# Rescheduling of the norm statistics and the split work at the start of the MLP phases (vector and scalar engines)

A Trainium2 kernel in raw Bass, reviewed for correctness before it was run.

## The reference

~~~python
import jax, jax.numpy as jnp
from jax import lax
import numpy as np
D_MODEL = 1024
BATCH = 1
SEQ = 512
DEPTH = 4
CHUNK = 64
N_MIXERS = 3
RMS_EPS = 1e-6
ROPE_THETA = 500000.0
NEG_INF = -1e30
D_FF = 4 * D_MODEL
MLA_HEADS = 8
MLA_NOPE = 128
MLA_ROPE = 64
MLA_V = 128
MLA_Q_LORA = 384
MLA_KV_LORA = 256
Q_BLOCK = 128
LRU_WIDTH = D_MODEL
LRU_BLOCKS = 8
LRU_BLOCK = LRU_WIDTH // LRU_BLOCKS
CONV_WIDTH = 4
LRU_C = 8.0
SWA_Q_HEADS = 16
SWA_KV_HEADS = 4
SWA_HEAD_DIM = D_MODEL // SWA_Q_HEADS
SWA_ROT_DIM = SWA_HEAD_DIM // 4
SWA_WINDOW = 128
SWA_WIN_CHUNKS = SWA_WINDOW // CHUNK
N_MLA_LAYERS = (DEPTH + 2) // 3
N_LRU_LAYERS = (DEPTH + 1) // 3
N_SWA_LAYERS = DEPTH // 3
kernel_name = 'hybrid_mla_rglru_swa_chunk_causal'
def _rmsnorm(x, g):
    xf = x.astype(jnp.float32)
    y = xf * lax.rsqrt(jnp.mean(xf * xf, axis=-1, keepdims=True) + RMS_EPS)
    return (y * g.astype(jnp.float32)).astype(x.dtype)
def _rope(x, positions, rot_dim):
    half = rot_dim // 2
    inv_freq = jnp.float32(ROPE_THETA) ** (-jnp.arange(half, dtype=jnp.float32) / half)
    ang = positions.astype(jnp.float32)[:, :, None, None] * inv_freq
    cos, sin = jnp.cos(ang), jnp.sin(ang)
    xr = x[..., :rot_dim].astype(jnp.float32)
    x1, x2 = xr[..., :half], xr[..., half:]
    rot = jnp.concatenate([x1 * cos - x2 * sin, x2 * cos + x1 * sin], axis=-1).astype(x.dtype)
    return jnp.concatenate([rot, x[..., rot_dim:]], axis=-1)
def _mla(h, positions, w_in, q_norm, kv_norm, w_uq, w_ukv, w_o):
    B, S, _ = h.shape
    proj = h @ w_in
    c_q, c_kv, k_rope = jnp.split(proj, [MLA_Q_LORA, MLA_Q_LORA + MLA_KV_LORA], axis=-1)
    q = (_rmsnorm(c_q, q_norm) @ w_uq).reshape(B, S, MLA_HEADS, MLA_NOPE + MLA_ROPE)
    q_nope = q[..., :MLA_NOPE]
    q_rope = _rope(q[..., MLA_NOPE:], positions, MLA_ROPE)
    kv = (_rmsnorm(c_kv, kv_norm) @ w_ukv).reshape(B, S, MLA_HEADS, MLA_NOPE + MLA_V)
    k_nope, v = kv[..., :MLA_NOPE], kv[..., MLA_NOPE:]
    k_rope = _rope(k_rope[:, :, None, :], positions, MLA_ROPE)[:, :, 0, :]
    scale = (MLA_NOPE + MLA_ROPE) ** -0.5
    chunk_id = jnp.arange(S) // CHUNK
    outs = []
    for s0 in range(0, S, Q_BLOCK):
        e = s0 + Q_BLOCK
        s = (jnp.einsum('bqhd,bkhd->bhqk', q_nope[:, s0:e], k_nope[:, :e])
             + jnp.einsum('bqhd,bkd->bhqk', q_rope[:, s0:e], k_rope[:, :e])).astype(jnp.float32) * scale
        mask = chunk_id[s0:e, None] >= chunk_id[None, :e]
        p = jax.nn.softmax(jnp.where(mask, s, NEG_INF), axis=-1).astype(v.dtype)
        outs.append(jnp.einsum('bhqk,bkhd->bqhd', p, v[:, :e]))
    o = jnp.concatenate(outs, axis=1).reshape(B, S, MLA_HEADS * MLA_V)
    return o @ w_o
def _lin_rec_combine(left, right):
    a1, b1 = left
    a2, b2 = right
    return (a1 * a2, a2 * b1 + b2)
def _rglru_block(h, w_in, conv_w, conv_b, w_rgate, b_rgate, w_igate, b_igate, lam, w_out):
    B, S, _ = h.shape
    gate_branch, xb = jnp.split(h @ w_in, 2, axis=-1)
    xp = jnp.pad(xb, ((0, 0), (CONV_WIDTH - 1, 0), (0, 0)))
    xc = conv_b
    for k in range(CONV_WIDTH):
        xc = xc + xp[:, k:k + S] * conv_w[k]
    xblk = xc.reshape(B, S, LRU_BLOCKS, LRU_BLOCK)
    r = jax.nn.sigmoid(jnp.einsum('bsnk,nkj->bsnj', xblk, w_rgate).reshape(B, S, LRU_WIDTH) + b_rgate)
    ig = jax.nn.sigmoid(jnp.einsum('bsnk,nkj->bsnj', xblk, w_igate).reshape(B, S, LRU_WIDTH) + b_igate)
    log_a = -LRU_C * r.astype(jnp.float32) * jax.nn.softplus(-lam.astype(jnp.float32))
    a = jnp.exp(log_a)
    u = jnp.sqrt(-jnp.expm1(2.0 * log_a)) * (ig * xc).astype(jnp.float32)
    _, hs = lax.associative_scan(_lin_rec_combine, (a, u), axis=1)
    y = jax.nn.gelu(gate_branch) * hs.astype(h.dtype)
    return y @ w_out
def _window_chunks(t):
    nc = t.shape[1]
    parts = [jnp.pad(t, ((0, 0), (o, 0), (0, 0), (0, 0), (0, 0)))[:, :nc]
             for o in range(SWA_WIN_CHUNKS - 1, -1, -1)]
    return jnp.concatenate(parts, axis=2)
def _swa(h, positions, w_in, b_in, sinks, w_o, b_o):
    B, S, _ = h.shape
    nc = S // CHUNK
    G = SWA_Q_HEADS // SWA_KV_HEADS
    qkv = h @ w_in + b_in
    q, k, v = jnp.split(qkv, [SWA_Q_HEADS * SWA_HEAD_DIM, (SWA_Q_HEADS + SWA_KV_HEADS) * SWA_HEAD_DIM], axis=-1)
    q = _rope(q.reshape(B, S, SWA_Q_HEADS, SWA_HEAD_DIM), positions, SWA_ROT_DIM)
    k = _rope(k.reshape(B, S, SWA_KV_HEADS, SWA_HEAD_DIM), positions, SWA_ROT_DIM)
    q = q.reshape(B, nc, CHUNK, SWA_KV_HEADS, G, SWA_HEAD_DIM)
    kw = _window_chunks(k.reshape(B, nc, CHUNK, SWA_KV_HEADS, SWA_HEAD_DIM))
    vw = _window_chunks(v.reshape(B, nc, CHUNK, SWA_KV_HEADS, SWA_HEAD_DIM))
    s = jnp.einsum('bcqhgd,bckhd->bchgqk', q, kw).astype(jnp.float32) * (SWA_HEAD_DIM ** -0.5)
    offs = jnp.repeat(jnp.arange(SWA_WIN_CHUNKS - 1, -1, -1), CHUNK)
    valid = jnp.arange(nc)[:, None] >= offs[None, :]
    s = jnp.where(valid[None, :, None, None, None, :], s, NEG_INF)
    sink = jnp.broadcast_to(sinks.astype(jnp.float32).reshape(SWA_KV_HEADS, G)[None, None, :, :, None, None],
                            s.shape[:-1] + (1,))
    p = jax.nn.softmax(jnp.concatenate([s, sink], axis=-1), axis=-1)[..., :-1].astype(vw.dtype)
    o = jnp.einsum('bchgqk,bckhd->bcqhgd', p, vw).reshape(B, S, SWA_Q_HEADS * SWA_HEAD_DIM)
    return o @ w_o + b_o
def _squared_relu_mlp(h, w1, w2):
    return jnp.square(jax.nn.relu(h @ w1)) @ w2
def setup_inputs(seed: int = 0) -> dict:
    key = jax.random.key(seed)
    ks = jax.random.split(key, 28)
    f32 = jnp.float32
    def nrm(k, shape, fan_in):
        return jax.random.normal(k, shape, f32) * (fan_in ** -0.5)
    def gain(k, shape):
        return 1.0 + 0.02 * jax.random.normal(k, shape, f32)
    def small(k, shape):
        return 0.01 * jax.random.normal(k, shape, f32)
    x = jax.random.normal(ks[0], (BATCH, SEQ, D_MODEL), f32)
    offset = jax.random.randint(ks[1], (BATCH, 1), 0, 128, dtype=jnp.int32) * CHUNK
    positions = (offset + jnp.arange(SEQ, dtype=jnp.int32)[None, :]).astype(jnp.int32)
    u = jax.random.uniform(ks[19], (N_LRU_LAYERS, LRU_WIDTH), f32, minval=0.9, maxval=0.999)
    pa = u ** (1.0 / LRU_C)
    lru_lambda = jnp.log(pa) - jnp.log1p(-pa)
    return {
        'x': x,
        'positions': positions,
        'norm_mix': gain(ks[2], (DEPTH, D_MODEL)),
        'norm_mlp': gain(ks[3], (DEPTH, D_MODEL)),
        'norm_final': gain(ks[4], (D_MODEL,)),
        'mla_w_in': nrm(ks[5], (N_MLA_LAYERS, D_MODEL, MLA_Q_LORA + MLA_KV_LORA + MLA_ROPE), D_MODEL),
        'mla_q_norm': gain(ks[6], (N_MLA_LAYERS, MLA_Q_LORA)),
        'mla_kv_norm': gain(ks[7], (N_MLA_LAYERS, MLA_KV_LORA)),
        'mla_w_uq': nrm(ks[8], (N_MLA_LAYERS, MLA_Q_LORA, MLA_HEADS * (MLA_NOPE + MLA_ROPE)), MLA_Q_LORA),
        'mla_w_ukv': nrm(ks[9], (N_MLA_LAYERS, MLA_KV_LORA, MLA_HEADS * (MLA_NOPE + MLA_V)), MLA_KV_LORA),
        'mla_w_o': nrm(ks[10], (N_MLA_LAYERS, MLA_HEADS * MLA_V, D_MODEL), MLA_HEADS * MLA_V),
        'lru_w_in': nrm(ks[11], (N_LRU_LAYERS, D_MODEL, 2 * LRU_WIDTH), D_MODEL),
        'lru_conv_w': nrm(ks[12], (N_LRU_LAYERS, CONV_WIDTH, LRU_WIDTH), CONV_WIDTH),
        'lru_conv_b': small(ks[13], (N_LRU_LAYERS, LRU_WIDTH)),
        'lru_w_rgate': nrm(ks[14], (N_LRU_LAYERS, LRU_BLOCKS, LRU_BLOCK, LRU_BLOCK), LRU_BLOCK),
        'lru_b_rgate': small(ks[15], (N_LRU_LAYERS, LRU_WIDTH)),
        'lru_w_igate': nrm(ks[16], (N_LRU_LAYERS, LRU_BLOCKS, LRU_BLOCK, LRU_BLOCK), LRU_BLOCK),
        'lru_b_igate': small(ks[17], (N_LRU_LAYERS, LRU_WIDTH)),
        'lru_lambda': lru_lambda,
        'lru_w_out': nrm(ks[18], (N_LRU_LAYERS, LRU_WIDTH, D_MODEL), LRU_WIDTH),
        'swa_w_in': nrm(ks[20], (N_SWA_LAYERS, D_MODEL, (SWA_Q_HEADS + 2 * SWA_KV_HEADS) * SWA_HEAD_DIM), D_MODEL),
        'swa_b_in': small(ks[21], (N_SWA_LAYERS, (SWA_Q_HEADS + 2 * SWA_KV_HEADS) * SWA_HEAD_DIM)),
        'swa_sinks': 0.5 * jax.random.normal(ks[22], (N_SWA_LAYERS, SWA_Q_HEADS), f32),
        'swa_w_o': nrm(ks[23], (N_SWA_LAYERS, SWA_Q_HEADS * SWA_HEAD_DIM, D_MODEL), SWA_Q_HEADS * SWA_HEAD_DIM),
        'swa_b_o': small(ks[24], (N_SWA_LAYERS, D_MODEL)),
        'mlp_w1': nrm(ks[25], (DEPTH, D_MODEL, D_FF), D_MODEL),
        'mlp_w2': nrm(ks[26], (DEPTH, D_FF, D_MODEL), D_FF),
    }
def reference(x, positions, norm_mix, norm_mlp, norm_final,
              mla_w_in, mla_q_norm, mla_kv_norm, mla_w_uq, mla_w_ukv, mla_w_o,
              lru_w_in, lru_conv_w, lru_conv_b, lru_w_rgate, lru_b_rgate, lru_w_igate, lru_b_igate,
              lru_lambda, lru_w_out,
              swa_w_in, swa_b_in, swa_sinks, swa_w_o, swa_b_o,
              mlp_w1, mlp_w2):
    for i in range(DEPTH):
        kind, j = i % N_MIXERS, i // N_MIXERS
        h = _rmsnorm(x, norm_mix[i])
        if kind == 0:
            y = _mla(h, positions, mla_w_in[j], mla_q_norm[j], mla_kv_norm[j],
                     mla_w_uq[j], mla_w_ukv[j], mla_w_o[j])
        elif kind == 1:
            y = _rglru_block(h, lru_w_in[j], lru_conv_w[j], lru_conv_b[j], lru_w_rgate[j], lru_b_rgate[j],
                             lru_w_igate[j], lru_b_igate[j], lru_lambda[j], lru_w_out[j])
        else:
            y = _swa(h, positions, swa_w_in[j], swa_b_in[j], swa_sinks[j], swa_w_o[j], swa_b_o[j])
        x = x + y
        x = x + _squared_relu_mlp(_rmsnorm(x, norm_mlp[i]), mlp_w1[i], mlp_w2[i])
    return _rmsnorm(x, norm_final)
_drawn_inputs = setup_inputs
def setup_inputs(seed=0):
    import zlib
    import numpy as np
    out = dict(_drawn_inputs(seed))
    spreads = {}
    factors = {'norm_mix': 2.971,
     'norm_final': 8.149,
     'mla_q_norm': 8.0,
     'mla_kv_norm': 8.0,
     'lru_conv_b': 2.93,
     'lru_b_rgate': 8.0,
     'lru_b_igate': 8.0,
     'swa_b_in': 8.0,
     'swa_sinks': 64.0,
     'swa_b_o': 8.0}
    for name, (base, spread) in spreads.items():
        noise = np.random.default_rng([zlib.crc32(name.encode()), seed]).standard_normal(out[name].shape)
        drawn = base * np.exp(spread * noise) if base else spread * noise
        out[name] = __import__('jax').numpy.asarray(drawn.astype(out[name].dtype))
    for name, factor in factors.items():
        out[name] = (out[name] * factor).astype(out[name].dtype)
    return out
~~~

## The kernel before

This version passed the check below.

Parts that the change does not touch are left out, as marked.

~~~python
from contextlib import ExitStack
import numpy as np
import concourse.bass as bass
from concourse import mybir
ALU = mybir.AluOpType
ACT = mybir.ActivationFunctionType
AX = mybir.AxisListType
F32 = mybir.dt.float32
F32R = mybir.dt.float32r
I32 = mybir.dt.int32
P = 128
D = 1024
T = 512
KC = D // P
F = 4 * D
DEPTH = 4
EPS = 1e-6
NEG = -1e30
CHUNK = 64
TURN = 6.283185
ROUND = 1.5 * 2.0 ** 23
H = 8
NOPE = 128
ROPE = 64
VD = 128
QL = 384
KVL = 256
SCALE = (NOPE + ROPE) ** -0.5
PAIRS = H // 2
QB = T // P
SW_H = 16
SW_G = 4
SW_D = 64
LRU_OUT = [(g, kp) for half in range(2) for g in range(2) for kp in (2 * half, 2 * half + 1)]
SLOTS = 4
UNIT = 3 * 2 * (NOPE + ROPE)
PAIR = 2 * T
SLICE = 1024
SLICES = F // SLICE
ARENA = 12816
BLOCK = 2 * T
HALF = T // 2
S_OFF = {3: 0, 2: 512, 1: 896, 0: 1152}
T_OFF = {0: 0, 1: 512, 2: 896, 3: 1152}
ATT = 1280
W_ATT = 2 * T
COLS = {}
# ... lines 48 to 53 left out
NCOLS = _at
C_IDENT, C_PERM = 0, 128
C_MASK = C_PERM + 2 * 128
C_FREQ = C_MASK
C_SIGN = C_FREQ + 2
C_BLOCK = C_SIGN + 2
C_PICK = C_BLOCK + QB
NCONST = C_PICK + 2 * 128
# ... lines 62 to 97 left out
def weight_plan():
# ... lines 99 to 151 left out
    def swa():
# ... lines 153 to 155 left out
        square("swa_o", 0, 2)
    for phase, (kind, i) in enumerate(PHASES):
        raw_starts.append(len(raws))
        {"mla": lambda: mla(i), "lru": lru, "swa": swa, "mlp": lambda: mlp(i), "final": lambda: None}[kind]()
# ... lines 160 to 169 left out
EXTRA = 2
LOADS = {"mla_in_tail": 2, "mla_uq": 4}
PHASES = [("mla", 0), ("mlp", 0), ("lru", 0), ("mlp", 1), ("swa", 0), ("mlp", 2), ("mla", 1), ("mlp", 3),
# ... lines 173 to 183 left out
def trunk(nc, A):
    raws, ops, raw_starts = weight_plan()
    with ExitStack() as ctx:
        def sb(name, shape, dt=F32):
            return ctx.enter_context(nc.sbuf_tensor(name, shape, dt))
        def sem(name):
            return ctx.enter_context(nc.semaphore(name))
        psum = ctx.enter_context(nc.psum_tensor("psum", [P, 4 * PAIR], F32))
        x = sb("x", [P, KC * T])
        h_hi, h_lo = sb("h_hi", [P, KC * T], F32R), sb("h_lo", [P, KC * T], F32R)
        with nc.sbuf_tensor("u_hi_f32", [P, KC * T], F32) as u_hi_f32:
            pass
        u_hi = sb("u_hi", [P, KC * T], F32R)
        with nc.sbuf_tensor("u_lo_f32", [P, KC * T], F32) as u_lo_f32:
# ... lines 198 to 202 left out
        with nc.sbuf_tensor("sq", [P, 2 * T], F32) as sq:
# ... lines 204 to 206 left out
        with nc.sbuf_tensor("var", [P, T], F32) as var:
            pass
        diag_hi = sb("diag_hi", [P, T], F32R)
        with nc.sbuf_tensor("root", [P, T], F32) as root:
# ... lines 211 to 220 left out
        with nc.sbuf_tensor("arena", [P, ARENA], F32) as arena:
# ... lines 222 to 274 left out
        QUERY_AREA = [3, 2] + 6 * [0]
        SCORES_AREA = 5 * [1] + 3 * [2]
# ... lines 277 to 290 left out
        HALVES = (slice(0, T), slice(T, D))
# ... lines 292 to 393 left out
        HI = [chunk(h_hi, k) for k in range(KC)]
        LO = [chunk(h_lo, k) for k in range(KC)]
        BLOCK_HI = [block_chunk(h_hi, k) for k in range(KC)]
        BLOCK_LO = [block_chunk(h_lo, k) for k in range(KC)]
        UHI = [chunk(u_hi, k) for k in range(KC)]
        ULO = [chunk(u_lo, k) for k in range(KC)]
        OHI, OLO = HI[4:] + UHI[:4], LO[4:] + ULO[:4]
        KHI, KLO = HI[:4], LO[:4]
        ROPE_Q = [UHI[5], UHI[6], UHI[7], ULO[5]]
        ROPE_KHI, ROPE_KLO = ULO[6], ULO[7]
        def gains(n):
            if n + 1 < len(PHASES) - 1:
                layer, is_mlp = divmod(n + 1, 2)
                return lambda k: ("norm_mlp" if is_mlp else "norm_mix", 8 * layer + k)
        def before_rotary(n):
            return n + 1 < len(PHASES) and PHASES[n + 1][0] in ("swa", "mla")
        block = ctx.enter_context(nc.Block())
        TURN_ROWS = 2 * QB * 4, 2 * QB * 4
# ... lines 412 to 414 left out
        WARM = 12
# ... lines 416 to 420 left out
        def _(sp):
# ... lines 422 to 444 left out
            def load():
# ... lines 446 to 451 left out
                if u[0] == "mla_in_tail":
# ... lines 453 to 456 left out
                    sp.dma_start(to[:, :, 192:256], src[:, :, 128:192]).then_inc(landed, 16)
                elif u[0] == "mla_uq":
                    to = to.rearrange("p (a n) -> p a n", a=3)
                    for hh in range(2):
# ... lines 461 to 477 left out
            for p in range(1, 4):
# ... lines 479 to 481 left out
                if p == 1:
                    for part in (slice(0, C_FREQ), slice(C_PICK, NCONST)):
                        sp.dma_start(const[:, part], A["const"][:, part]).then_inc(const_loaded, 16)
            for n, (kind, i) in enumerate(PHASES):
                end = raw_starts[n + 1]
                if kind == "swa":
                    sp.dma_start(swa_m["bv"], A["swa_bv"].partition_broadcast(P)).then_inc(extra_loaded, 16)
                    sp.dma_start(swa_m["sinks"], A["swa_sinks"].partition_broadcast(P)).then_inc(extra_loaded, 16)
                if kind == "mlp":
                    load_until(end - 8)
                    if before_rotary(n):
                        load_positions(sp, pos_loaded)
                    if n + 2 == len(PHASES):
                        sp.dma_start(norm_row, A["norm_row"].partition_broadcast(P)).then_inc(norm_row_loaded, 16)
                load_until(end)
# ... lines 497 to 505 left out
        def _(pe):
# ... lines 507 to 686 left out
            def turn_x(b):
# ... lines 688 to 690 left out
                if b == 0:
                    pe.wait_ge(x_ready, 4 * (SLICES * sum(k == "mlp" for k, _ in PHASES) - 1))
                for k in range(KC):
                    mm = nc.tensor.transpose(area(a)[:, k * P:(k + 1) * P], chunk(x, k)[:, b * P:(b + 1) * P], ident)
                mm.then_inc(x_turned, 1)
            def down_by_rows():
                claim(0)
                for kp in range(4):
                    if kp == 1:
                        turn_x(0)
                        turn_x(1)
                    elif kp == 3:
                        turn_x(2)
                        turn_x(3)
# ... lines 705 to 1173 left out
            pe.wait_ge(ones_rounded, 1)
            for n, (kind, i) in enumerate(PHASES):
                if kind == "mla":
                    mla(i)
                elif kind == "mlp":
                    mlp(i, last=n + 2 == len(PHASES))
                elif kind == "lru":
                    lru()
                elif kind == "swa":
                    swa()
                passed.append(dict(c.n))
        @block.vector
        def _(dve):
# ... lines 1187 to 1196 left out
            def split(n):
                for _ in range(n):
# ... lines 1199 to 1210 left out
                                                      exact(high[:, :, ropes]), ALU.subtract)
                    else:
                        ins = nc.vector.tensor_tensor(w_lo[:, to], tile, exact(w_hi[:, to]), ALU.subtract)
                    ins.then_inc(w_ready, 1)
                    c.add("unit")
                    if op.role == "A11":
                        a21, = op.others
                        dve.wait_ge(w_loaded[a21.slot], a21.landed)
                        nc.vector.tensor_tensor(tile, tile, raw_tile(a21), ALU.add).then_inc(sums_made, 1)
                    elif op.role == "A11+A21":
                        a22, _ = op.others
                        dve.wait_ge(w_loaded[a22.slot], a22.landed)
                        nc.vector.tensor_tensor(tile, tile, raw_tile(a22), ALU.add).then_inc(sums_made, 1)
                    elif op.role == "A11+A21+A22":
                        a22, a21 = op.others
                        nc.vector.tensor_tensor(raw_tile(a21), raw_tile(a21), raw_tile(a22), ALU.add
                                                ).then_inc(sums_made, 1)
                    elif op.role == "A21+A22":
                        b, a = op.others
                        nc.vector.tensor_tensor(raw_tile(b), raw_tile(b), raw_tile(a), ALU.add).then_inc(sums_made, 1)
            def sum_ready():
                c.add("psum_done")
                dve.wait_ge(psum_done, c.now("psum_done"))
            def units_passed(n):
                c.add("tensor_unit", n)
                dve.wait_ge(unit_done, c.now("tensor_unit"))
            def prepare(p, gain, blocks=False):
                for k in (2 * p, 2 * p + 1):
                    c.add("h")
                    c.add("squares")
                    dve.wait_ge(h_hi_done, c.now("h"))
                    high, low, rows = ((BLOCK_HI[k], BLOCK_LO[k], two(chunk(x, k))) if blocks
                                       else (HI[k], LO[k], chunk(x, k)))
                    nc.vector.scalar_tensor_tensor(out=low, in0=rows, scalar=col(*gain(k)),
                                                   in1=exact(high), op0=ALU.mult, op1=ALU.subtract
                                                   ).then_inc(h_ready, 1)
            def newton(out, r, v, t, scale=1.0):
                link(nc.vector.tensor_tensor(t, r, r, ALU.mult))
                link(nc.vector.tensor_tensor(t, t, v, ALU.mult))
                link(nc.vector.tensor_scalar(t, t, -0.5 * scale, 1.5 * scale, ALU.mult, ALU.add))
                link(nc.vector.tensor_tensor(out, r, t, ALU.mult))
            def root_ready():
                c.add("root")
                dve.wait_ge(root_done, c.now("root"))
            def sums_lo():
                c.add("sums")
                dve.wait_ge(sums_hi_done, c.now("sums"))
                nc.vector.tensor_tensor(ssq_lo, ssq[:, :], exact(ssq_hi), ALU.subtract).then_inc(sums_lo_done, 1)
            def norm_rows():
                sum_ready()
                root_ready()
                free(nc.vector.tensor_scalar(var[:, :], bank(2), 1.0 / D, EPS, ALU.mult, ALU.add), 2)
                link(nc.vector.reciprocal(root[:, :], root[:, :]))
                newton(rstd[:, :], root[:, :], var[:, :], rstd2[:, :])
            def norm_var():
                sum_ready()
                root_ready()
                link(nc.vector.tensor_scalar(var[:, :], bank(3, 1), 1.0 / D, EPS, ALU.mult, ALU.add))
            def norm_scale():
                link(nc.vector.reciprocal(root[:, :], root[:, :]))
                newton(rstd[:, :], root[:, :], var[:, :], rstd2[:, :])
                link(nc.vector.tensor_tensor(rstd2[:, :], rstd[:, :], rstd[:, :], ALU.mult))
            def by_tokens(to, row):
                dve.wait_ge(const_loaded, 32)
                blocks = var[:, :].rearrange("p (b n) -> p b n", b=QB)
                link(nc.vector.tensor_tensor(blocks, row[:, :].rearrange("p (b n) -> p b n", b=QB),
                                             ident.unsqueeze(1).to_broadcast([P, QB, P]), ALU.mult))
                link(nc.vector.tensor_reduce(to, blocks, AX.X, ALU.add))
            scales_hi, scales_lo = scales_r[:, 0:QB], scales_r[:, QB:2 * QB]
            def high_part(t):
                link(nc.vector.tensor_copy(scales_hi, t))
                return scales_hi
            def diagonal(to, t, ready):
                nc.vector.tensor_tensor(to[:, :].rearrange("p (b n) -> p b n", b=QB),
                                        ident.unsqueeze(1).to_broadcast([P, QB, P]),
                                        exact(t).unsqueeze(2).to_broadcast([P, QB, P]), ALU.mult).then_inc(ready, 1)
            def norm_columns(out, a, n, inner=False, scale=1.0, spread=True):
                sum_ready()
                if inner:
                    free(nc.vector.scalar_tensor_tensor(out=var4, in0=bank(a)[:, 0:QB], scalar=1.0 / n, in1=rstd2_4,
                                                        op0=ALU.mult, op1=ALU.mult), a)
                else:
                    free(nc.vector.tensor_scalar(var4, bank(a)[:, 0:QB], 1.0 / n, None, ALU.mult), a)
                dve.wait_ge(area_free[a], c.now(f"area{a}"))
                nc.vector.tensor_scalar(var4, var4, EPS, None, ALU.add).then_inc(var_ready, 1)
                root_ready()
                link(nc.vector.reciprocal(root4, root4))
                newton(out, root4, var4, step4, scale)
                if inner:
                    link(nc.vector.tensor_tensor(out, out, rstd4, ALU.mult))
                if not spread:
                    return
                dve.wait_ge(const_loaded, 32)
                diagonal(diag_hi, high_part(out), diag_hi_ready)
                link(nc.vector.tensor_tensor(scales_lo, out, exact(scales_hi), ALU.subtract))
                diagonal(diag_lo, scales_lo, diag_lo_ready)
                if not inner:
                    link(nc.vector.tensor_tensor(rstd2_4, rstd4, rstd4, ALU.mult))
            def spread_in(to, a=2):
                sum_ready()
                free(nc.vector.tensor_copy(to, bank(a)), a)
                dve.wait_ge(area_free[a], c.now(f"area{a}"))
            def squares_of(q):
                c.add(f"area{q}")
                dve.wait_ge(area_free[q], c.now(f"area{q}"))
                r = chunk(mlp_m["relu"], 2 * q, 2)
                nc.vector.tensor_tensor(r, r, r, ALU.mult).then_inc(squared, 1)
            def low_of_squares(q):
                c.add("u_hi")
                dve.wait_ge(u_hi_done, c.now("u_hi"))
                nc.vector.tensor_tensor(chunk(u_lo, 2 * q, 2), chunk(mlp_m["relu"], 2 * q, 2),
                                        exact(chunk(u_hi, 2 * q, 2)), ALU.subtract).then_inc(u_ready, 1)
            def add_scaled(g):
                for q in range(2):
                    a = 2 * g + q
                    if q == 0:
# ... lines 1327 to 1335 left out
            def add_rows(g, b):
                if g == 1:
                    dve.wait_ge(last_bank, b + 1)
                elif b == 0:
                    sum_ready()
                elif b == 2:
                    units_passed(4)
                if g == 0:
# ... lines 1344 to 1347 left out
            def rows_down():
# ... lines 1349 to 1355 left out
                dve.wait_ge(norm_row_loaded, 16)
                dve.wait_ge(x_ready, 4 * (SLICES * sum(k == "mlp" for k, _ in PHASES) - 1))
                dve.wait_ge(u_ready, jobs["last u"])
                for b in range(QB):
                    dve.wait_ge(rows_added, b + 1)
                    nc.vector.tensor_tensor(out_rows[b][:, HALVES[0]], rows[b][:, HALVES[0]], norm_row[:, HALVES[0]],
                                            ALU.mult).then_inc(rows_weighted, 1)
                dve.wait_ge(rows_squared, QB)
                link(nc.vector.tensor_scalar(first_var, row_sums[:, 0:QB], 1.0 / D, EPS, ALU.mult, ALU.add))
                c.add("tensor_unit", 4)
                for a, n in enumerate((1, 1, 3, 3)):
                    c.add(f"area{a}", n)
            def turned_lo(to, source):
                c.add("turned_hi")
                dve.wait_ge(turned_hi_done, c.now("turned_hi"))
                nc.vector.tensor_tensor(by_chunk(to[1]), source, exact(by_chunk(to[0])), ALU.subtract
                                        ).then_inc(turned_ready, 1)
            def product_passed():
                c.add("tensor_unit")
                dve.wait_ge(unit_done, c.now("tensor_unit"))
            def u_lo_of(g, j):
                c.add("u_hi")
                dve.wait_ge(u_hi_done, c.now("u_hi"))
                block = (first_tokens, other_tokens)[j]
                nc.vector.tensor_tensor(tokens_of(u_lo, g, j), by_chunk(block), exact(tokens_of(u_hi, g, j)),
                                        ALU.subtract).then_inc(u_ready, 1)
            def seven_products(g):
                xy, own = (0, 1) if g == 0 else (2, 3)
                r = c.now("rounds")
                c.add("rounds")
                c.add("tensor_unit", 3)
                split(1)
                if r % 7 == 0:
                    nc.vector.tensor_tensor(b21, b21, b11, ALU.add).then_inc(turned_made, 1)
                split(1)
                if r % 7 == 0:
                    turned_lo(T4, b21)
                elif g == 1:
                    u_lo_of(0, 1)
                split(1)
                product_passed()
                dve.wait_ge(c_copied, 3 * r + 1)
                nc.vector.tensor_tensor(c11, bank(xy, 1), c11, ALU.add).then_inc(c_added, 1)
                split(1)
                product_passed()
                dve.wait_ge(c_copied, 3 * r + 3)
                nc.vector.tensor_tensor(c22, c22, bank(xy, 0), ALU.subtract).then_inc(c_added, 1)
                split(1)
                product_passed()
                free(nc.vector.tensor_tensor(c21, bank(own, 0), c21, ALU.subtract), own)
                split(1)
                u_lo_of(g, 0)
                c.add("tensor_unit")
                split(1)
                c.add(f"area{xy}")
            def mlp(gain):
                c.add("gained", 4)
                dve.wait_ge(gained_done, c.now("gained"))
                nc.vector.tensor_tensor(b11, b11, b12, ALU.subtract).then_inc(turned_made, 1)
                c.add("gained", 4)
                dve.wait_ge(gained_done, c.now("gained"))
                nc.vector.tensor_tensor(b12, b12, b22, ALU.subtract).then_inc(turned_made, 1)
                split(1)
                turned_lo(T1, b11)
                sums_lo()
                turned_lo(T3, b12)
                nc.vector.scalar_tensor_tensor(out=b11, in0=b11, scalar=-1.0, in1=b22, op0=ALU.mult,
                                               op1=ALU.subtract).then_inc(turned_made, 1)
                split(1)
                turned_lo(T2, b11)
                squares_of(0)
                split(1)
                low_of_squares(0)
                norm_var()
                squares_of(1)
                split(1)
                low_of_squares(1)
                c.add("psum_done")
                c.add("tensor_unit", 4)
                for s in range(SLICES):
                    if s:
                        seven_products(0)
                    seven_products(1)
                    u_lo_of(1, 1)
                    if s == 0:
                        norm_scale()
                    if s + 1 == SLICES:
                        break
                    split(4)
                    add_scaled(0)
                    split(4)
                    add_scaled(1)
                if not gain:
                    rows_down()
                    return
                split(4)
                for g in range(2):
                    add_scaled(g)
                    prepare(2 * g, gain)
                    prepare(2 * g + 1, gain)
                    split(3 if g == 0 else 1)
            def add_product(gain, bias=None, units=(4, 4)):
                for g in range(2):
                    for q in range(2):
                        a = 2 * g + q
                        if q == 0:
                            sum_ready()
                        else:
                            units_passed(units[g])
                        if bias is None:
                            free(nc.vector.tensor_tensor(chunk(x, 2 * a, 2), chunk(x, 2 * a, 2), area(a), ALU.add), a)
                        else:
                            for b in range(2):
                                k = 2 * a + b
                                add = nc.vector.scalar_tensor_tensor(out=chunk(x, k), in0=bank(a, b),
                                                                     scalar=col(bias, k), in1=chunk(x, k),
                                                                     op0=ALU.add, op1=ALU.add)
                            free(add, a)
                    prepare(2 * g, gain, blocks=True)
                    prepare(2 * g + 1, gain, blocks=True)
                    split(3 if g == 0 else 1)
            def rotate(rows, swapped, a, scratch, wide=False):
                f = two if wide else (lambda t: t)
                tab = (lambda t: twice(t[:, :])) if wide else (lambda t: t[:, :])
                free(nc.vector.tensor_tensor(f(scratch), f(swapped), tab(sin), ALU.mult), a)
                link(nc.vector.tensor_tensor(f(rows), f(rows), tab(cos), ALU.mult))
                if not wide:
                    link(nc.vector.tensor_tensor(rows, rows, scratch, ALU.add))
            kraw = swa_m["p"][:, 0:PAIR]
            nmax = small[:, 0:16]
# ... lines 1486 to 1493 left out
            def mla(j, gain):
                if j:
                    sums_lo()
                    split(2)
                    norm_rows()
# ... lines 1499 to 1549 left out
                def latent_scales():
# ... lines 1551 to 1556 left out
                    nc.vector.tensor_scalar(var8, var8, EPS, None, ALU.add).then_inc(var_ready, 1)
                    root_ready()
                    link(nc.vector.reciprocal(root8, root8))
                    newton(scale8, root8, var8, step8)
# ... lines 1561 to 1694 left out
            def lru(gain):
                m = lru_m
                sums_lo()
                split(2)
                norm_rows()
# ... lines 1700 to 1703 left out
                def fill_pads(g):
                    for k in range(4 * g, 4 * g + 4):
                        if k == 0:
                            sum_ready()
                        elif k == 2:
                            units_passed(4)
                        elif k == 4:
                            dve.wait_ge(xc_done, 4)
                            sum_ready()
                        elif k == 6:
                            units_passed(4)
                        a = (0, 1, 3, 2)[k // 2]
# ... lines 1716 to 1815 left out
            def swa(gain):
                m = swa_m
                scratch = m["rot"]
                sums_lo()
                split(2)
                norm_rows()
# ... lines 1822 to 1913 left out
            def final():
                for b in range(QB):
# ... lines 1916 to 1918 left out
                    nc.vector.scalar_tensor_tensor(out=var4[:, one], in0=row_sums[:, QB + b:QB + b + 1], scalar=1.0 / D,
                                                   in1=first_var[:, one], op0=ALU.mult, op1=ALU.add
                                                   ).then_inc(var_ready, 1)
                    root_ready()
                    link(nc.vector.reciprocal(root4[:, one], root4[:, one]))
                    link(nc.vector.tensor_tensor(step4[:, one], root4[:, one], root4[:, one], ALU.mult))
# ... lines 1925 to 1961 left out
            add_squares(3)
            for n, (kind, i) in enumerate(PHASES):
                if kind == "final":
                    final()
# ... lines 1966 to 1970 left out
        def _(act):
# ... lines 1972 to 2010 left out
            def prepare(p, gain, ready, blocks=False):
# ... lines 2012 to 2024 left out
                if p == 3:
                    c.add("squares_added", 7)
            def sums_hi():
                act.wait_ge(squares_added, c.now("squares_added"))
                nc.scalar.activation(ssq_hi, ssq[:, :], ACT.Copy).then_inc(sums_hi_done, 1)
            def norm_root(sums=bank(2)):
                sum_ready()
                nc.scalar.activation(root[:, :], sums, ACT.Sqrt, bias=eps_col, scale=1.0 / D).then_inc(root_done, 1)
# ... lines 2033 to 2038 left out
                c.add("psum_done")
            def relu_of(q):
                if q == 0:
                    act.wait_ge(psum_done, c.now("psum_done") + 2)
                else:
                    units_passed(4)
                nc.scalar.activation(chunk(mlp_m["relu"], 2 * q, 2), area(q), ACT.Relu).then_inc(area_free[q], 1)
            def high_of_squares(q):
                c.add("squared")
                act.wait_ge(squared, c.now("squared"))
                nc.scalar.activation(chunk(u_hi, 2 * q, 2), chunk(mlp_m["relu"], 2 * q, 2), ACT.Copy
                                     ).then_inc(u_hi_done, 1)
            def down_passed():
                c.add("psum_done")
                c.add("tensor_unit", 4)
                c.add("x_ready", 2)
            def rows_down():
                def x_rows(b):
                    act.wait_ge(x_turned, b + 1)
                    nc.scalar.activation(rows[b], area(2 + b % 2), ACT.Copy).then_inc(area_free[2 + b % 2], 1)
                split(1)
                x_rows(0)
                x_rows(1)
                split(2)
                x_rows(2)
                x_rows(3)
                split(1)
                for b in range(QB):
                    square_rows(0, b)
                c.add("psum_done")
                c.add("tensor_unit", 8)
            def square_rows(g, b):
                one = QB * g + b
                act.wait_ge(rows_added, one + 1)
                nc.scalar.activation(chunk(x, one), rows[b][:, HALVES[g]], ACT.Square,
                                     accum_out=row_sums[:, one:one + 1]).then_inc(rows_squared, 1)
            def turned_hi(to, source):
                c.add("turned")
                act.wait_ge(turned_made, c.now("turned"))
                nc.scalar.activation(by_chunk(to[0]), source, ACT.Copy).then_inc(turned_hi_done, 1)
            def product_passed():
                c.add("tensor_unit")
                act.wait_ge(unit_done, c.now("tensor_unit"))
            def u_hi_of(g, j):
                block = (first_tokens, other_tokens)[j]
                link(nc.scalar.activation(block, block, ACT.Square))
                nc.scalar.activation(tokens_of(u_hi, g, j), by_chunk(block), ACT.Copy).then_inc(u_hi_done, 1)
            def seven_products(g):
                xy, own = (0, 1) if g == 0 else (2, 3)
                r = c.now("rounds")
                c.add("rounds")
                product_passed()
                act.wait_ge(u_ready, c.now("u_ready") - 1)
                nc.scalar.activation(c11, bank(xy, 0), ACT.Copy).then_inc(c_copied, 1)
                split(1)
                if r % 7 == 0:
                    turned_hi(T4, b21)
                elif g == 1:
                    u_hi_of(0, 1)
                split(1)
                product_passed()
                product_passed()
                nc.scalar.activation(c21, bank(xy, 0), ACT.Copy).then_inc(c_copied, 1)
                act.wait_ge(u_ready, c.now("u_ready"))
                need(act, x_ready, c.now("x_ready"))
                nc.scalar.activation(c22, bank(own, 0), ACT.Copy).then_inc(c_copied, 1)
                split(1)
                c.add("tensor_unit", 3)
                split(2)
                act.wait_ge(c_added, 2 * r + 2)
                link(nc.scalar.activation(c22, c22, ACT.Relu))
                split(1)
                act.wait_ge(area_free[own], jobs["round", r][1])
                link(nc.scalar.activation(first_tokens, first_tokens, ACT.Relu))
                u_hi_of(g, 0)
                product_passed()
                nc.scalar.activation(c12, bank(xy, 0), ACT.Relu).then_inc(area_free[xy], 1)
                split(1)
                act.wait_ge(area_free[xy], jobs["round", r][0])
                c.add("u_ready", 2)
            def half_gained(n, ks):
                for k in ks:
                    half = first_half if k < 4 else other_half
                    nc.scalar.activation(chunk(half, k % 4), chunk(x, k), ACT.Copy, scale=col(*gains(n)(k))
                                         ).then_inc(gained_done, 1)
            def mlp(n, gain):
                half_gained(n - 1, range(4 if PHASES[n - 1][0] == "mla" else 0, KC))
                split(1)
                turned_hi(T1, b11)
                sums_hi()
                turned_hi(T3, b12)
                split(1)
                turned_hi(T2, b11)
                relu_of(0)
                split(1)
                high_of_squares(0)
                relu_of(1)
                norm_root(bank(3, 1))
                c.add("psum_done")
                split(1)
                high_of_squares(1)
                c.add("u_ready", 2)
                for s in range(SLICES):
                    if s:
                        seven_products(0)
                    seven_products(1)
                    u_hi_of(1, 1)
                    if s + 1 == SLICES:
                        break
                    split(4)
                    down_passed()
                    split(4)
                    down_passed()
                if not gain:
                    rows_down()
                    return
                split(4)
                for g in range(2):
                    down_passed()
                    def ready(p):
                        act.wait_ge(x_ready, c.now("x_ready") - 1 + p % 2)
                    prepare(2 * g, gain, ready)
                    prepare(2 * g + 1, gain, ready)
                    split(3 if g == 0 else 1)
                    if g == 0 and before_rotary(n):
                        tables_from_turns(1 if PHASES[n + 1][0] == "swa" else 0)
            def after_mixer(n, gain):
                def ready(p):
                    act.wait_ge(area_free[p], passed[n][f"area{p}"])
                for g in range(2):
                    c.add("psum_done")
                    c.add("tensor_unit", 4)
                    prepare(2 * g, gain, ready, blocks=True)
                    prepare(2 * g + 1, gain, ready, blocks=True)
                    split(3 if g == 0 else 1)
                    if g == 0 and PHASES[n][0] == "mla":
                        half_gained(n, range(4))
            def rotary_tables(which, a=3):
                sum_ready()
                sign = const[:, C_SIGN + which:C_SIGN + which + 1]
                nc.scalar.activation(sin[:, :], bank(a, 0), ACT.Sin, scale=sign)
                nc.scalar.activation(cos[:, :], bank(a, 1), ACT.Sin, scale=TURN).then_inc(area_free[a], 1)
            def tables_from_turns(which):
                c.add("turns_spread", 16 * TURN_ROWS[which])
                act.wait_ge(turns_spread, c.now("turns_spread"))
                sign = const[:, C_SIGN + which:C_SIGN + which + 1]
                nc.scalar.activation(sin[:, :], tab_m["wide_sin"], ACT.Sin, scale=sign)
                nc.scalar.activation(cos[:, :], tab_m["wide_cos"], ACT.Sin, scale=TURN).then_inc(tables_ready, 1)
            def head_hi(o_hi):
                sum_ready()
                nc.scalar.activation(o_hi, bank(3, 1), ACT.Copy).then_inc(o_hi_done, 1)
            def mla(n, j, gain):
                if j:
                    sums_hi()
                    split(2)
                    norm_root()
                    split(2)
                else:
# ... lines 2197 to 2347 left out
            def lru(n, gain):
                m = lru_m
                sums_hi()
                e, s = small[:, 8:16], small[:, 0:8]
                link(nc.scalar.activation(s, col("lambda", 0, 8), ACT.Abs))
                nc.scalar.activation(e, s, ACT.Exp, scale=-1.0).then_inc(lam_exp, 1)
                split(2)
                norm_root()
                split(2)
                def first_tap(k):
# ... lines 2358 to 2451 left out
            def swa(n, gain):
                m = swa_m
                sums_hi()
                split(2)
                norm_root()
                split(2)
                def done(*name):
# ... lines 2459 to 2535 left out
            c.add("squares_added", 7)
            for n, (kind, i) in enumerate(PHASES):
                if kind == "final":
                    for b in range(QB):
# ... lines 2540 to 2553 left out
        def _(pool):
# ... lines 2555 to 2630 left out
            c.add("added", KC - 1)
            for n, (kind, i) in enumerate(PHASES):
                if kind == "mla":
                    c.add("squares")
# ... lines 2635 to 2658 left out
                if kind == "mlp" and before_rotary(n):
                    angles(1 if PHASES[n + 1][0] == "swa" else 0)
                if n + 2 < len(PHASES):
                    squares_of_x()
_OUT = (1, T, D)
def kernel(**inputs):
# ... lines 2665 to 2689 left out
    A = {k[3:]: nc.dram_tensor(k, v.shape, _mybir.dt.from_np(v.dtype), kind="ExternalInput").ap()
         for k, v in arrays.items()}
    A["out"] = nc.dram_tensor("out", (T, D), _mybir.dt.float32, kind="ExternalOutput").ap()
# ... lines 2693 to 2697 left out
~~~

## The change

The change takes the RMS-norm statistics off the critical start of each MLP phase. The sums of squares are rounded as soon as the first half of x is scaled (after an "mla" phase, once the second half is scaled too), and the vector engine reads the variance without waiting for the square root. The scalar engine's square root and its second `high_of_squares` move into the first round of seven products, behind the first product's copy. The reciprocal root is needed only in `norm_scale`, so the wait for it moves there.

~~~diff
--- before.py
+++ after.py
@@ -1263,11 +1263,11 @@
                 link(nc.vector.reciprocal(root[:, :], root[:, :]))
                 newton(rstd[:, :], root[:, :], var[:, :], rstd2[:, :])
             def norm_var():
                 sum_ready()
-                root_ready()
                 link(nc.vector.tensor_scalar(var[:, :], bank(3, 1), 1.0 / D, EPS, ALU.mult, ALU.add))
             def norm_scale():
+                root_ready()
                 link(nc.vector.reciprocal(root[:, :], root[:, :]))
                 newton(rstd[:, :], root[:, :], var[:, :], rstd2[:, :])
                 link(nc.vector.tensor_tensor(rstd2[:, :], rstd[:, :], rstd[:, :], ALU.mult))
             def by_tokens(to, row):
@@ -1411,23 +1411,23 @@
             def mlp(gain):
                 c.add("gained", 4)
                 dve.wait_ge(gained_done, c.now("gained"))
                 nc.vector.tensor_tensor(b11, b11, b12, ALU.subtract).then_inc(turned_made, 1)
+                sums_lo()
                 c.add("gained", 4)
                 dve.wait_ge(gained_done, c.now("gained"))
                 nc.vector.tensor_tensor(b12, b12, b22, ALU.subtract).then_inc(turned_made, 1)
                 split(1)
                 turned_lo(T1, b11)
-                sums_lo()
                 turned_lo(T3, b12)
                 nc.vector.scalar_tensor_tensor(out=b11, in0=b11, scalar=-1.0, in1=b22, op0=ALU.mult,
                                                op1=ALU.subtract).then_inc(turned_made, 1)
                 split(1)
                 turned_lo(T2, b11)
                 squares_of(0)
-                split(1)
+                norm_var()
                 low_of_squares(0)
-                norm_var()
+                split(1)
                 squares_of(1)
                 split(1)
                 low_of_squares(1)
                 c.add("psum_done")
@@ -2091,12 +2091,17 @@
                 act.wait_ge(u_ready, c.now("u_ready") - 1)
                 nc.scalar.activation(c11, bank(xy, 0), ACT.Copy).then_inc(c_copied, 1)
                 split(1)
                 if r % 7 == 0:
+                    norm_root(bank(3, 1))
+                    c.add("psum_done")
+                    high_of_squares(1)
+                    split(1)
                     turned_hi(T4, b21)
-                elif g == 1:
-                    u_hi_of(0, 1)
-                split(1)
+                else:
+                    if g == 1:
+                        u_hi_of(0, 1)
+                    split(1)
                 product_passed()
                 product_passed()
                 nc.scalar.activation(c21, bank(xy, 0), ACT.Copy).then_inc(c_copied, 1)
                 act.wait_ge(u_ready, c.now("u_ready"))
@@ -2121,23 +2126,24 @@
                     half = first_half if k < 4 else other_half
                     nc.scalar.activation(chunk(half, k % 4), chunk(x, k), ACT.Copy, scale=col(*gains(n)(k))
                                          ).then_inc(gained_done, 1)
             def mlp(n, gain):
-                half_gained(n - 1, range(4 if PHASES[n - 1][0] == "mla" else 0, KC))
+                if PHASES[n - 1][0] != "mla":
+                    half_gained(n - 1, range(4))
+                    sums_hi()
+                    half_gained(n - 1, range(4, KC))
+                else:
+                    half_gained(n - 1, range(4, KC))
+                    sums_hi()
                 split(1)
                 turned_hi(T1, b11)
-                sums_hi()
                 turned_hi(T3, b12)
                 split(1)
                 turned_hi(T2, b11)
                 relu_of(0)
                 split(1)
                 high_of_squares(0)
                 relu_of(1)
-                norm_root(bank(3, 1))
-                c.add("psum_done")
-                split(1)
-                high_of_squares(1)
                 c.add("u_ready", 2)
                 for s in range(SLICES):
                     if s:
                         seven_products(0)
~~~

## The check

The check is the build for the chip, then a run in the instruction-level simulator with its race detector on. The run must end, and the outputs must be finite and agree with the reference within bounds. The ways it can end:

A. it passes
B. a data race: two accesses to the same memory (SBUF, PSUM or DRAM) that nothing orders, a PSUM bank conflict among them
C. a semaphore race: a wait that different increments can meet, or an increment or clear that is not ordered with a wait and can change what the wait sees
D. deadlock or hang: instructions wait on each other for ever, whether the build finds the cycle, the simulator stops, or the run times out
E. NaN or inf turns up in an output or on the way
F. wrong values: finite, but they differ from the reference by more than the check allows
G. a read of memory that was never written or still holds another tile's data, or an access out of bounds
H. the build refuses the kernel: no space, an operand or instruction that the hardware rules do not allow, or a check of the builder such as low-precision accumulation
I. the chip stops the program with an error

## The review, before the run

**Split counts.** This is the riskiest area. `split(n)` exists on both engines and walks one shared list of weight units. The vector side subtracts `exact(w_hi[:, to])`, the high part. Its body is partly omitted, so it is inferred that the scalar `split` writes that part and that the vector `split` waits for it. In the old code both engines make equal numbers of calls wherever both sides are visible.

- Vector, old: 4 before the first round and 7 in a round, so 11. New: after `b12`, after the second `b11`, after `low_of_squares(0)` and after `squares_of(1)`, which is still 4, plus 7. Total 11.
- Scalar, old: 4 before the round (the fourth after `norm_root`) and 1+1+1+2+1+1 = 7 in it. Total 11.
- Scalar, new: the fourth call is gone from `mlp`, leaving 3. For `r % 7 == 0` the round has one call after `c11`, one after `high_of_squares(1)`, none after `turned_hi(T4, b21)` because that call now sits under `else:`, then 1+2+1+1. That is 7. Total 10.

The call that left `mlp` was re-created in the round, but the round's own second call was dropped for that trip. `rounds` advances 1 + 2·3 = 7 per MLP phase, so this branch runs once in each of four phases. The scalar engine ends four units short.

**Consequence in round 0.** The scalar engine makes its 5th split, then `turned_hi(T4, b21)`, then two `product_passed()` waits and the `c21` and `c22` copies. Only then comes its 6th split. The vector engine makes its 5th split, adds `b21`, makes its 6th split, and only then runs `turned_lo(T4, b21)`. So T4's low part waits for the scalar 6th split, which waits for products 2 and 3.

The vector line that computes `bank(own, 0)` minus `c21` suggests that the bank copied into `c21` is the T4 product. If so, the tensor engine waits for T4 low and the cycle closes in the first MLP phase. The tensor code is not shown, so this step is an inference.

If T4 is used only later, the lag persists and grows by one per MLP phase. The vector engine's last splits, and the products that need those units, then wait for high parts that never come. Both cases end in a hang.

**PSUM bank(3,1).** The vector engine now reads it in `norm_var` without `root_ready()`, and the scalar engine reads it in `norm_root`. Per the Trainium skill's page "PSUM — Partial Sum Buffer", two readers on different engines can collide. They are ordered here: `norm_var` precedes `low_of_squares(0)`, which raises `u_ready`. The scalar round waits `act.wait_ge(u_ready, c.now("u_ready") - 1)` before reaching `norm_root`. Safe.

**Reuse of bank(3,1).** Apart from `norm_root`, a round with g=1 reads `bank(2,0)`, `bank(2,1)` and `bank(3,0)` only. The release of area 3 follows `c_copied` at 3r+3, and the scalar engine raises that after `norm_root`. Safe.

**`psum_done` on the scalar engine.** `relu_of(0)` waits for now+2 without adding. `norm_root` adds 1 and the explicit `c.add` adds 1, with no other use of the counter between. The final count is unchanged.

**`u_ready`.** The first wait needs only `low_of_squares(0)`. `high_of_squares(1)` comes before the full wait ahead of `c22`. No cycle here.

**`sums_hi` and `sums_lo`.** Unless the phase before is "mla", the scalar engine runs `half_gained` on four chunks, `sums_hi`, then the other four. The vector engine waits for 4, then the sums, then 8. After an "mla" phase the first four are already done in `after_mixer`, and `sums_hi` follows the other four. `lru` and `swa` already call `sums_hi` first, so the squares appear not to need later scalar work. Safe.

**`root` and `var`.** `norm_scale` now holds `root_ready()`, and `norm_var` and `newton` use the same values as before. Numerics, shapes and dtypes are unchanged.

**Remaining doubt.** A hidden build-time assertion on the unit count could refuse the kernel first. An ordering once implied by a split's wait could also loosen by one unit and show as a race.

The place that deserves the least trust is the `r % 7 == 0` branch of the scalar `seven_products`, together with the call removed from scalar `mlp`.

A 3%, B 3%, C 1%, D 88%, E 0.5%, F 1.5%, G 1%, H 1.5%, I 0.5%.

Forecast: D.

## The result

The version deadlocked.

~~~text
DeadlockException: Deadlock detected!
simulate(): machine quiescent with 9 timeline(s) still parked — deadlock:
  core 0 I-14162: parked on SemWait { wait: SyncWait { sync_type: semaphore, id: 127, ant_name: Some("w_hi_done"), wait_mode: sem_ge_imm, wait_value: Some(54), wait_reg: None }, receive_overhead_ns: 7 }
  core 0 I-14164: parked on DeviceAcquire { device: Engine { engine: DVE, component: WAIT_STAGE }, role: OTHER, parts: DeviceParts { mask: 65535, mode: 0 } }
  core 0 I-14166: parked on DeviceAcquire { device: Engine { engine: DVE, component: WAIT_STAGE }, role: OTHER, parts: DeviceParts { mask: 65535, mode: 0 } }
  core 0 I-14168: parked on DeviceAcquire { device: Engine { engine: DVE, component: WAIT_STAGE }, role: OTHER, parts: DeviceParts { mask: 65535, mode: 0 } }
  core 0 I-17334: parked on SemWait { wait: SyncWait { sync_type: semaphore, id: 153, ant_name: Some("u_ready"), wait_mode: sem_ge_imm, wait_value: Some(6), wait_reg: None }, receive_overhead_ns: 4 }
  core 0 I-175: parked on SemWait { wait: SyncWait { sync_type: semaphore, id: 128, ant_name: Some("w_ready"), wait_mode: sem_ge_imm, wait_value: Some(54), wait_reg: None }, receive_overhead_ns: 0 }
  core 0 I-19965: parked on SemWait { wait: SyncWait { sync_type: semaphore, id: 139, ant_name: Some("squares"), wait_mode: sem_ge_imm, wait_value: Some(23), wait_reg: None }, receive_overhead_ns: 35 }
  core 0 I-19967: parked on DeviceAcquire { device: Engine { engine: Pool, component: WAIT_STAGE }, role: OTHER, parts: DeviceParts { mask: 65535, mode: 0 } }
  core 0 I-2743: parked on SemWait { wait: SyncWait { sync_type: semaphore, id: 125, ant_name: Some("c_copied"), wait_mode: sem_ge_imm, wait_value: Some(9), wait_reg: None }, receive_overhead_ns: 12 }
  Core 0: DVE waits for ACT, ACT waits for DVE.
  Core 0: DVE is stuck at I-14162 (TensorTensor, kernel.py:1213): w_hi_done (Sem127) is 53 and must be >= 54. ACT I-17338 (Activation, kernel.py:1996) would add 1, but comes 3 instructions after I-17334, where ACT is stuck; 370 more instructions would add to it.
  Core 0: ACT is stuck at I-17334 (EventSemaphore, just before kernel.py:2109): u_ready (Sem153) is 5 and must be >= 6. DVE I-14164 (TensorTensor, kernel.py:1380) would add 1, but comes 1 instruction after I-14162, where DVE is stuck; 62 more instructions would add to it.
  Core 0: PE is stuck at I-2743 (EventSemaphore, just before kernel.py:517): c_copied (Sem125) is 8 and must be >= 9. ACT I-17335 (Activation, kernel.py:2109) would add 1, but comes 1 instruction after I-17334, where ACT is stuck; 75 more instructions would add to it.
[cut]
~~~

## The repair

A later version passed the same check. Against the failing version:

~~~diff
--- before.py
+++ after.py
@@ -2091,22 +2091,21 @@
                 act.wait_ge(u_ready, c.now("u_ready") - 1)
                 nc.scalar.activation(c11, bank(xy, 0), ACT.Copy).then_inc(c_copied, 1)
                 split(1)
                 if r % 7 == 0:
                     norm_root(bank(3, 1))
                     c.add("psum_done")
                     high_of_squares(1)
                     split(1)
                     turned_hi(T4, b21)
-                else:
-                    if g == 1:
-                        u_hi_of(0, 1)
-                    split(1)
+                elif g == 1:
+                    u_hi_of(0, 1)
+                split(1)
                 product_passed()
                 product_passed()
                 nc.scalar.activation(c21, bank(xy, 0), ACT.Copy).then_inc(c_copied, 1)
                 act.wait_ge(u_ready, c.now("u_ready"))
                 need(act, x_ready, c.now("x_ready"))
                 nc.scalar.activation(c22, bank(own, 0), ACT.Copy).then_inc(c_copied, 1)
                 split(1)
                 c.add("tensor_unit", 3)
                 split(2)
~~~

## Why

**The fault.** `split` on the scalar engine (ACT) and `split` on the vector engine (DVE) walk the same weight units. ACT raises `w_hi_done` (kernel.py:1996 in the message). DVE waits for it before `nc.vector.tensor_tensor(w_lo[:, to], tile, exact(w_hi[:, to]), ALU.subtract)` (line 1213). DVE therefore cannot finish its work on a unit before ACT has made its call for that unit, so a count that falls short on ACT leaves DVE waiting until ACT catches up.

The change took one `split(1)` out of scalar `mlp` and put one into the `if r % 7 == 0:` branch. It also moved the round's own second `split(1)` under `else:`. On a trip with `r % 7 == 0`, ACT therefore makes 7 calls. With only 3 calls left in `mlp`, it has made 10 by the end of that round, against 11 on DVE.

**Which trip hangs.** The tensor engine waits for `c_copied` to reach 9, and it is 8. Each round adds three, so ACT has done `c11` and `c21` of round 2 and not `c22`. Round 2 has g = 1 in slice s = 1 of the first MLP phase. ACT is stuck just before line 2109, which is the `c22` copy.

Calls within this phase, up to that point:

- ACT: 3 + 7 (round 0) + 8 (the two `split(4)`) + 7 (round 1) + 2 = 27.
- DVE: 4 + 7 + 8 + 7 = 26, and in round 2 it is at its second `split(1)`, the 28th.

The difference is the message's 53 against 54, if 26 units were passed before the phase. The lines that would show the 26 are left out, but the gap of one does not depend on them.

**The cycle, in code order.**

- DVE in round 2: second `split(1)` (waits for 54), then `u_lo_of(0, 1)`, which raises `u_ready` to 6 (line 1380).
- ACT in round 2: `act.wait_ge(u_ready, c.now("u_ready"))` (6 needed, 5 present), then the `c22` copy, then the `split(1)` that would raise `w_hi_done` to 54.

Each engine's increment stands behind its own wait, so neither moves. The 6 checks out: two from `low_of_squares`, two from round 0 and its trailing `u_lo_of(1, 1)`, one from round 1, and one from `u_lo_of(0, 1)`. The tensor engine is a victim, since it waits for that `c22` copy.

**Why rounds 0 and 1 got through.** ACT's wait before `c22` needed `u_ready` at 2 in round 0 and at 4 in round 1. DVE issues both before the second `split(1)` of that round, so a lag of one unit only delayed it. Round 2 is the first in which the needed increment follows that split.

**The repair.** It changes `else:` with a nested `if g == 1:` back to `elif g == 1:` and moves `split(1)` out of the branch. Trips with `r % 7 != 0` execute the same calls as in the failing version. Only the trip with `r % 7 == 0` gains a call, after `turned_hi(T4, b21)`. ACT then has 3 + 8 = 11, and in round 2 it has made 28 calls before its `u_ready` wait.

This restores the count, so it cures the fault, and the repaired version passed. The other edits (`norm_var`, `norm_scale`, the places of `sums_hi` and `sums_lo`, `norm_root` and `high_of_squares(1)` in the round) stay as they were and are not the cause.

**Not settled.** The tensor engine's use of T4 is not printed. How the lag would have ended without round 2's cycle is not run.

## On a chip

The same program would hang on a chip, because both waits are real semaphore waits and each increment stands later in the stream of an engine that is itself waiting. This rests on the code and on the Trainium skill's "Debugging Trainium Hangs", which lists unsatisfiable semaphore waits as a cause of kernel hangs; no chip run is shown.

## The review in hindsight

The review was right, and the deciding step was the count of `split` calls on both engines: "That is 7. Total 10." against 11, with the lost call traced to the `else:`.

The path to the hang was wrong in its details. It suggested that "the bank copied into `c21` is the T4 product" and that a cycle might close in round 0. The run refutes that. DVE cannot reach `turned_lo(T4, b21)` until ACT's sixth call, which follows the `c21` copy, and ACT went on to round 2.

The real flaw is "**`u_ready`.** ... No cycle here." Only the first trip was checked. With the lag of one already found, tracing round 2 would have shown it. DVE's `elif g == 1: u_lo_of(0, 1)` stands after its second `split(1)`, while ACT waits for that increment before the `c22` copy and makes its missing call only afterwards. The fallback, a lag that bites in the "last splits", placed the hang too late.

## What to carry to other kernels

When two engines consume one list of units through separate code, count the calls on each side per branch and per trip after any move. A call moved into a branch must not displace the one that branch already shared with the others. Once a lag of one is found, follow it through later trips: it may pass some rounds as mere delay and deadlock at the first where the awaited increment sits behind the lagging call.
